# A change to a kernel

A Trainium2 kernel in raw Bass. Each change is traced through the code before it is run; then its result is given, and at the end why.

## The inputs

From the reference program:

~~~python
D_MODEL = 1024
BATCH = 1
SEQ = 512
DEPTH = 2
GRID_W = 64
CTX_LEN = 256
D_FF = 4 * D_MODEL
N_MOD = 6
MLA_HEADS = 8
QK_NOPE = 64
QK_ROPE = 32
QK_DIM = QK_NOPE + QK_ROPE
V_DIM = 64
MLA_WIDTH = MLA_HEADS * V_DIM
Q_LORA = 256
KV_LORA = 128
AXIS_DIM = QK_ROPE // 2
ROPE_THETA = 10000.0
Q_BLOCK = 128
SM_SCALE = 1.0 / math.sqrt(QK_DIM)
CONF_WIDTH = 256
CONF_K = 31
SC_WIDTH = 256
SC_K = 3
MIX_WIDTH = MLA_WIDTH + CONF_WIDTH + SC_WIDTH
Q_END = Q_LORA
KV_START = Q_END
KV_END = KV_START + KV_LORA
ROPE_END = KV_END + QK_ROPE
CONF_END = ROPE_END + 2 * CONF_WIDTH
IN_WIDTH = CONF_END + 3 * SC_WIDTH
EPS = 1e-6
DN_HEADS = 4
DN_DK = 128
DN_DV = 128
DN_CONV = 4
DN_CHUNK = 64
DN_WIDTH = DN_HEADS * DN_DV
POOL_WINDOWS = (2, 4, 8, 16)
POOL_GROUP = 128
POOL_WIDTH = POOL_GROUP * len(POOL_WINDOWS)
SA_HEADS = 4
SA_HEAD_DIM = 128
SA_WIDTH = SA_HEADS * SA_HEAD_DIM
IDX_HEADS = 4
IDX_DIM = 64
TOPK_MAX = 256
NORM_EPS = 1e-6
N_BRANCH = 3
BRANCH_WIDTH = 512
def setup_inputs(seed=0):
    out = dict(first_inputs(seed))
    for name, value in second_inputs(seed + 1).items():
        if name != "x":
            out[name + "_2"] = value
    return out
def setup_inputs(seed=0):
    import zlib
    import numpy as np
    out = dict(_drawn_inputs(seed))
    spreads = {}
    factors = {'g_q': 7.514,
     'conf_dw_b': 5.848,
     'conf_ln_g': 3.876,
     'conf_ln_b': 8.0,
     'norm_g_2': 3.262,
     'gate_b_2': 8.0,
     'dn_onorm_2': 8.0,
     'q_norm_2': 8.0,
     'k_norm_2': 8.0}
    for name, (base, spread) in spreads.items():
        noise = np.random.default_rng([zlib.crc32(name.encode()), seed]).standard_normal(out[name].shape)
        drawn = base * np.exp(spread * noise) if base else spread * noise
        out[name] = jnp.asarray(drawn.astype(out[name].dtype))
    for name, factor in factors.items():
        out[name] = (out[name] * factor).astype(out[name].dtype)
    return out
~~~

## The kernel

This version passes the check below. Parts that the changes do not touch are left out, as marked.

~~~python
import math
from contextlib import ExitStack
from itertools import chain
import numpy as np
import concourse.bass as bass
from concourse import mybir
L = 2
NH, QD = 8, 96
BIG = 1.0e30
SMALL = -3.0e38
MARK = -3.3e38
SM1 = 1.0 / math.sqrt(96.0)
SM2 = 128.0 ** -0.5
NR, NS, AHEAD = 3, 3, 2
F32, F32R = mybir.dt.float32, mybir.dt.float32r
ALU, ACT, AX = mybir.AluOpType, mybir.ActivationFunctionType, mybir.AxisListType
IN1 = {"cf": [(416, 928)], "zt": [(0, 416)], "sc": [(1184, 1696)], "sb": [(928, 1184)]}
# ... lines 18 to 20 left out
LAYER = {"c0": 0, "l0": 0, "c1": 1, "l1": 1, "mc0": 0, "ml0": 0, "ml1": 1}
def width(cols):
    return sum(b - a for a, b in cols)
def plan():
# ... lines 25 to 28 left out
    def mix(n):
        i = LAYER[n]
        for key in (("zt",) if n == "c1" else ("cf", "zt", "sc", "sb")):
            block((key, n), "w_in", (i,), 0, 8, IN1[key])
        if n != "c1":
            for h in range(2):
                out.append((("wq", n), "w_q_b", (i,), 0, 2, [(384 * h, 384 * h + 384)]))
        out.append((("wkv", n), "w_kv_b", (i,), 0, 1, [(0, 1024)]))
        if n != "c1":
            for h in range(2):
                for row in (512, 0):
                    block(("wo", n, h), "w_o", (i,), row, 4, [(512 * h, 512 * h + 512)])
    def mlp(n):
        i = LAYER[n]
# ... lines 43 to 47 left out
    mix("c0")
    mix("l0")
    mlp("mc0")
    mix("c1")
    mlp("ml0")
    mix("l1")
    mlp("ml1")
    for i in range(L):
# ... lines 56 to 59 left out
            for h in range(2):
                at = 5452 + 1024 * n + 512 * h
                block(("gate", i, n, h), "w_in_2", (i,), 0, 8, [(at, at + 512)])
                block(("br", i, n, h), "w_branch_2", (i, n), 0, 4, [(512 * h, 512 * h + 512)])
# ... lines 64 to 71 stand in the diff
COLS2 = [("norm_g_2", 8), ("gate_b_2", 24), ("conv_w_2", 48), ("dn_onorm_2", 1), ("pool_scale_2", 4)]
ROWS2 = [("a_log_2", 4), ("dt_bias_2", 4), ("q_norm_2", 128), ("k_norm_2", 128)]
def places(parts):
    at, out = 0, {}
# ... lines 76 to 82 left out
def constants():
    at, n = places(CONSTS)
# ... lines 85 to 90 left out
    put("ml", np.where(j < i, 0.0, -BIG))
    put("mu", np.where(i <= j, 0.0, -BIG))
    put("lev", np.stack([(i // (2 << s) == j // (2 << s)) & ((i >> s) % 2 == 1) & ((j >> s) % 2 == 0)
                         for s in range(7)], 1))
    put("tri", np.where(j <= i, 3.3e38, SMALL))
    put("cb", np.where(j <= i, 0.0, -BIG))
# ... lines 97 to 100 left out
    def tables(pos, dim):
        inv = (10000.0 ** (-np.arange(0, dim, 2, dtype=np.float64) / dim)).astype(np.float32)
        ang = (pos.astype(np.float32)[:, None] * inv[None, :]).astype(np.float64)
# ... lines 104 to 118 left out
class Signal:
    def __init__(self, handle):
        self.h, self.n, self.at, self.total = handle, 0, {}, 0
# ... lines 122 to 126 left out
    def landed(self, *events):
        self.n += 16
        for e in events:
            self.at[e] = self.n
        return 16
# ... lines 132 to 134 left out
    def wait_ge(self, sig, event):
        value = event if isinstance(event, int) else sig.at[event]
        if self.met.get(sig, 0) < value:
            self.met[sig] = value
            self.e.wait_ge(sig.h, value)
class Blank:
    def wait_ge(self, *a, **k):
        return self
    def then_inc(self, *a, **k):
        return self
# ... lines 145 to 147 left out
    def wait_ge(self, sig, event):
        return None
def run(steps):
    for _ in steps:
        pass
def weave(main, side, rate, late=0.0, finish=True):
    due, left = -rate * late, True
    for gap in main:
        due += rate if gap is None else 0.0
        n = gap or 0
        while due >= 1.0:
            due -= 1.0
            n += 1
        while left and n:
            left = next(side, "end") != "end"
            n -= 1
        yield gap
    if finish and left:
        run(side)
def onward(steps, n):
    for _ in range(n):
        next(steps)
    return steps
def then(steps, work, *args):
    yield from steps
# ... lines 173 to 178 left out
SIGNALS = ("loaded", "ctx", "inputs", "gemm", "turned", "product", "w_hi", "w_lo", "act", "dve", "pool", "out")
class Ctx:
    def __init__(self, nc, stack, srcs):
        self.nc, self.stack, self.src = nc, stack, srcs
        self.units = plan()
        self.of = {}
        for u, unit in enumerate(self.units):
            self.of.setdefault(unit[0], []).append(u)
        self.size = [u[4] * width(u[5]) for u in self.units]
        self.offs, at = [], 0
# ... lines 189 to 194 left out
        self.order, self.seen, self.where = [], set(), {}
        self.slot, self.pos, self.cut = {}, {}, []
# ... lines 197 to 202 left out
    def use(self, item):
        if item not in self.seen:
            self.seen.add(item)
            self.order.append(item)
    def settle(self):
        self.line = [u for kind, u in self.order if kind == "w"]
        self.pos = {u: n for n, u in enumerate(self.line)}
        self.cut = [u for u in self.line if not self.direct(u)]
        self.slot = {u: n for n, u in enumerate(self.cut)}
    def fetches(self):
        at = {item: n for n, item in enumerate(self.order)}
        def free(item):
            kind, u = item
            if kind == "m":
                old = self.mod_before(*u)
                n = -1 if old is None else at[("m", old)]
                return max(n, at[("w", self.of[("w2", "ml0", 3, 1)][-1])]) if u[0] == 1 and u[1] >= 6 else n
            n = self.pos[u] - NR
            if n < 0:
                return -1
            old = self.line[n]
            if self.direct(old):
                return at[("w", old)]
            return at[("w", next(w for w in self.line[max(n - AHEAD, 0):] if not self.direct(w)))]
        first = [("m", (0, g)) for g in range(4)]
        return sorted((item for item in self.order if item not in first), key=free)
    def raw(self, u):
        return self.RAW[self.pos.get(u, 0) % NR][:, 0:self.size[u]]
# ... lines 231 to 234 left out
    def turned_p(self, n, t):
        return self.WX[t % 2][self.slot.get(self.of[("wo", n, 0)][t // 2], 0) % NS]
    def turned_o(self, n):
        W = self.WX[0][self.slot.get(self.of[("wo", n, 0)][2], 0) % NS]
        return [W[:, 0:128], W[:, 128:256]]
    def last_read(self, u, part):
        key, n, h = (*self.units[u][0], 0, 0)[0:3]
        at = self.of[(key, n, h)].index(u) if key == "wo" and h == 0 else 4
        nt = 2 if n == "c0" else 4
        return (n, (NH - 1) * nt + 2 * at + part) if 2 * at + part < nt else None
    def s_of(self, u):
        return self.s_raw[self.pos.get(u, 0) % NR]
    def before_in_slot(self, u):
        n = self.slot[u] - NS
        return self.cut[n] if n >= 0 else None
# ... lines 250 to 255 left out
    def bank(self, key):
        return self.BK[self.where[key]]
    def pair(self, key):
        n = self.where[key]
        return self.PS[:, 512 * n:512 * n + 1024]
    def at(self, off, shape, dt=F32):
# ... lines 262 to 269 left out
    def memory(self):
# ... lines 271 to 284 left out
        (self.K, self.cols2, self.rows2, self.half, self.st, self.st2, self.hgb), a = self.row(
            a, [[128, NCC], [128, L, NC2], [128, L, NR2], [128, 16], [128, 64], [128, 64], [128, L, 24]])
        two = a
        (self.XC, self.cols1, self.SCV, self.TH, self.MODS, self.SA1, self.GP, self.LN, self.rs), a = self.row(
            a, [[128, 2, 1024], [128, L, NC1], [128, 8, 2], [128, 8, 2], [128, L, 48, 2], [128, L, 2, 8, 2],
                [128, L, 2, 8, 2], [128, L, 2, 256], [128, 16]])
# ... lines 291 to 294 left out
        self.MROW, mix = self.row(a, [[128, 128]] * 2)
        more, _ = self.row(mix, [[128, 8, 128]] * 4)
        self.RING += more
        (self.Z8, self.QTM, self.CV, self.S2), early = self.row(
            mix, [[128, 2048], [128, 4, 768], [128, 2, 512], [128, 2, 512]])
# ... lines 300 to 312 left out
        self.XN, self.TM = {"mix": xn0}, {"mix": tm}
        self.Y, self.ROW = {}, {}
        (self.Y["c0"], self.ROW["c0"]), _ = self.row(mix + 8192, [[128, 2, 1024], [128, 1024]])
        (x0, x1, tm), _ = self.row(one + 13056 + 4096, [[128, 512], [128, 512], [128, 1024]])
        self.XN["c1"], self.TM["c1"] = x0, tm
# ... lines 318 to 321 left out
        for n, off, T in (("mc0", mix, 256), ("ml0", ring, 512), ("ml1", ring, 512)):
# ... lines 323 to 361 left out
    def latent(self, n):
        if n == "c1":
# ... lines 364 to 366 left out
    def con(self, name):
        return self.K[:, self.CC[name][0]:self.CC[name][1]]
    def c1(self, name, i):
        return self.cols1[:, i, self.C1[name][0]:self.C1[name][1]]
# ... lines 371 to 374 left out
def prep_of(c, n):
# ... lines 376 to 379 left out
    i, m, s = LAYER[n], n[0] == "m", int(n.strip("m")[0] == "c")
    prev = {"c0": None, "l0": None, "mc0": "c0", "c1": "mc0", "ml0": "l0", "l1": "ml0", "ml1": "l1"}[n]
    read = {"c0": None, "l0": ("wo", "c0", 1), "mc0": ("wo", "l0", 1), "c1": ("w1", "ml0", 3, 1),
            "ml0": ("w1", "mc0", 3, 1), "l1": ("zt", "c1"), "ml1": ("wo", "l1", 1)}[n]
    return (c.XC if s else c.X, 2 if s else 4, lambda k: c.SA1[:, i, int(m), k, s:s + 1],
            lambda k: c.MODS[:, i, 24 * m + k, s:s + 1], n if m or n == "c1" else "mix", prev, read)
def pe_program(P, c):
    p = P.e
    loaded, gemm, turned, product = c.s["loaded"], c.s["gemm"], c.s["turned"], c.s["product"]
    w_hi, w_lo, act, dve, pool = c.s["w_hi"], c.s["w_lo"], c.s["act"], c.s["dve"], c.s["pool"]
    ident = c.con("ident")
    main, side = [4, 5, 6, 7], [4, 5, 6, 7]
# ... lines 392 to 396 left out
    def bank(ring, key, *freed, held=False):
        n = next(n for n in ring if n not in kept)
        ring.remove(n)
# ... lines 400 to 403 left out
        c.where[key] = n
        return c.BK[n]
    def done(*keys):
        for key in keys:
            kept.discard(c.where[key])
    def pair(ring, key, *freed):
        n = next(n for n in ring if n % 2 == 0 and n + 1 in ring)
        for m in (n, n + 1):
            ring.remove(m)
            ring.append(m)
            opened(m, freed)
        c.where[key] = n
# ... lines 416 to 420 left out
    def product_gemm(stage, mode, parts, T, w, tiles, ready, freed, first=0, banks=(0, 1, 2, 3)):
        aH, aL = parts
        nb = T // 128 if mode == "TM" else w // 128
        for kh, u in enumerate(c.of[stage]):
# ... lines 425 to 427 left out
            P.wait_ge(w_hi, ("cut", u))
            P.wait_ge(w_lo, ("cut", u))
            for k in range(2):
# ... lines 431 to 434 left out
                for b in range(nb):
                    if kk == 0:
                        opened(banks[b], freed(b))
                        c.where[(stage, b)] = banks[b]
# ... lines 439 to 451 left out
    def mods(i, lo, hi, ring):
        def turn(g):
            B = bank(ring, ("mt", i, g), (dve, ("mcol", i, g)))
            P.wait_ge(act, ("mrow", i, g))
            p.transpose(B[:, 0:98], c.MROW[g % 2][0:98, :], ident[0:98, 0:98]).then_inc(
                turned.h, turned.up(("mt", i, g)))
        for g in range(lo, hi):
            c.use(("m", (i, g)))
            slots = c.mod_slots(i, g)
            B = bank(ring, ("mod", i, g), (act, ("mrow", i, g)))
            P.wait_ge(dve, "scv")
            for q, n in enumerate(slots):
                P.wait_ge(c.s_mod[n], (i, 4 * g + q))
            for k in range(8):
                for q, n in enumerate(slots):
                    m = p.matmul(B[32 * q:32 * q + 2, 0:128], c.SCV[:, k, :], c.RING[n][:, k, :], start=k == 0,
                                 stop=k == 7)
            m.then_inc(product.h, product.up(("mod", i, g)))
            if g > lo:
                turn(g - 1)
            yield
        turn(hi - 1)
    def norm_rows():
        for i in range(L):
            B = bank(main, ("ln", i), (act, ("ln", i)))
            for j, name in enumerate(("conf_ln_g", "conf_ln_b")):
                for k in range(2):
                    at = 256 * j + 128 * k
                    m = p.matmul(B[:, at:at + 128], c.c1(name, i)[:, k:k + 1].to_broadcast([128, 128]), ident,
                                 start=True, stop=True)
            m.then_inc(product.h, product.up(("ln", i)))
    def turned_x(n, k, B):
        x, nt, scale, shift, scratch, prev, read = prep_of(c, n)
        turns([B[:, 128 * t:128 * t + 128] for t in range(nt)], [x[:, t, 128 * k:128 * k + 128] for t in range(nt)],
              ("pt", n, k))
    def prep(n):
        x, nt, scale, shift, scratch, prev, read = prep_of(c, n)
# ... lines 489 to 495 stand in the diff
        turned_x(n, 2, bank(main, ("pt", n, 2), (dve, ("pl", n, 2))))
        yield 0
        B = bank(main, ("rb", n), (act, ("rb", n)))
        P.wait_ge(pool, ("rstd", n))
        for t in range(nt):
            m = p.matmul(B[:, 128 * t:128 * t + 128], c.st[:, 8 + t:9 + t].to_broadcast([128, 128]), ident,
                         start=True, stop=True)
        m.then_inc(product.h, product.up(("rb", n)))
        yield 0
        yield 0
        for k in range(3, 11):
            if k == 3:
                c.where[("pt", n, k)] = c.where[("rb", n)]
                opened(c.where[("rb", n)], ((dve, ("pl", n, k)),))
                turned_x(n, k, c.bank(("pt", n, k)))
            elif k < 8:
                turned_x(n, k, bank(main, ("pt", n, k), (dve, ("pl", n, k))))
            yield 0
    def prepared(n):
        return lambda k: ((act, ("ph", n, k)), (dve, ("pl", n, k)))
    def row_of(n, i, m, s):
        Q = pair(main, ("row", n), (act, ("row", n)))
        P.wait_ge(pool, ("gp", i, m))
        for j in range(8):
            m_ = p.matmul(Q[:, 128 * j:128 * j + 128], c.GP[:, i, m, j, s:s + 1].to_broadcast([128, 128]), ident,
                          start=True, stop=True)
        m_.then_inc(product.h, product.up(("row", n)))
    def attention(n, nk, nt, tail):
# ... lines 524 to 526 left out
        def load_head(h):
            Q = pair(heads, ("head", n, h), (act, ("qt", n, h)), (dve, ("ktr", n, h, 0)))
            kept.add(c.where[("head", n, h)])
# ... lines 530 to 535 left out
        def load_rest(h):
# ... lines 537 to 540 left out
            opened(c.where[("head", n, h)], ((dve, ("kt", n, h)),))
# ... lines 542 to 612 left out
    def put(n, c0, t, ring):
        B = bank(ring, ("put", n, c0, t), (dve, ("ml", n, c0, t)))
        if c0:
            src = c.M1
            P.wait_ge(pool, ("m1", n, t))
            P.wait_ge(gemm, ("end", ("sb", n)))
        else:
            nt = 4 if n[0] == "l" else 2
            src = c.Z8[:, 512 * t:512 * t + 512]
            P.wait_ge(dve, ("at", n, t))
        turns([B[:, 128 * k:128 * k + 128] for k in range(4)], [src[:, 128 * k:128 * k + 128] for k in range(4)],
# ... lines 624 to 639 left out
    def mix(n):
# ... lines 641 to 643 left out
        rope, short = n[0] == "l", n == "c1"
# ... lines 645 to 647 left out
        if not short:
            yield from product_gemm(("cf", n), "FM", AT, T, 512, 8, ready,
                                    lambda b: ((act, ("cfu", n, b) if b < 2 else ("cfg", n, b)),))
            for k in range(2):
                c.where[("cvo", n, k)] = 4 + k
                opened(4 + k, ((dve, ("cv", n, k)),))
            main[:] = [6, 7]
# ... lines 655 to 660 left out
        ring = [2, 3, 0, 1] if short else main
# ... lines 662 to 666 left out
        if not short:
            yield from product_gemm(("sb", n), "FM", AT, T, 256, 8, ready, lambda b: ((dve, ("sb", n, b)),))
            us = c.of[("wq", n)]
# ... lines 670 to 675 left out
            main[:] = [4, 5, 6, 7]
# ... lines 677 to 685 left out
        u, = c.of[("wkv", n)]
# ... lines 687 to 734 left out
    def chunk(i, n, D, turn_of):
# ... lines 736 to 820 left out
        while turn_of[0] < n:
# ... lines 822 to 858 left out
    def pool_part(i):
# ... lines 860 to 864 left out
        u, = c.of[("pw", i)]
# ... lines 866 to 877 left out
    def delta_in(i, keys):
        for key in keys:
            yield from product_gemm((key, i), "FM", (c.AH, c.AL), 512, 512, 8, prepared(f"d{i}"), lambda b: (
                (dve, ("za", i, b)) if key == "za" else (act, ("u4", i, key, b)),))
            if key == "ka":
                B = bank(main, ("gc", i), (dve, ("gc", i)))
# ... lines 884 to 886 left out
    def turn_heads(i, key, TM):
        for h in range(4):
            B = bank(main, ("th", i, key, h), (act, ("th", i, key, h)))
# ... lines 890 to 892 left out
    def sparse_in(i):
# ... lines 894 to 899 left out
        for h in range(5):
            B = bank(main, ("ix", i, h), (act, ("ix", i, h)))
# ... lines 902 to 952 left out
    def layer(i):
        first = onward(prep(f"d{i}"), 5)
# ... lines 955 to 958 left out
        main[:] = [0, 1, 2, 3]
        side[:] = [4, 5, 6, 7]
        yield from weave(pool_part(i), delta(i), 0.48)
        main[:] = [4, 5, 6, 7]
        yield from sparse_in(i)
        main[:] = [0, 1, 2, 3]
        side[:] = [4, 5, 6, 7]
        yield from weave(gate_part(i), sparse(select, attend, i), 0.57)
        main[:] = [4, 5, 6, 7]
# ... lines 968 to 971 left out
            yield from product_gemm(("wout", i, h), "TM", (c.AH, c.AL), 512, 512, 8,
                                    lambda k: ((act, ("mrh", i, k)), (dve, ("mrl", i, k))),
                                    lambda b: ((dve, ("x", f"d{i}", h, b)),))
# ... lines 975 to 984 stand in the diff
    g = prep("l0")
    run(weave(project("c0"), both(rest, g, 4), 0.4))
    next(g)
    run(weave(mix("l0"), g, 0.5))
    rest = onward(weave(heads("l0"), mods(1, 0, 6, [6, 7]), 0.22), 4 * NH + 2)
    row_of("l0", 0, 0, 0)
    next(rest)
    g = prep("mc0")
    run(weave(project("l0"), both(rest, g, 4), 0.4))
    next(g)
    run(weave(mlp("mc0", prep("ml0"), 0.8), g, 0.5))
    run(mlp("ml0", prep("c1"), 0.4))
    keys = onward(mix("c1"), 9)
    g = onward(prep("l1"), 4)
# ... lines 999 to 1001 left out
    run(weave(mix("l1"), g, 0.5))
    rest = onward(weave(heads("l1"), mods(1, 6, 12, [6, 7]), 0.22), 4 * NH + 2)
    row_of("l1", 1, 0, 0)
    next(rest)
    run(weave(project("l1"), rest, 0.4))
    g = onward(prep("ml1"), 5)
# ... lines 1008 to 1018 left out
def lanes(chunk, c):
# ... lines 1020 to 1026 left out
    while left:
# ... lines 1028 to 1037 left out
        for _ in chosen:
            yield
def act_program(A, c):
    a = A.e
# ... lines 1042 to 1049 stand in the diff
                A.wait_ge(gemm, ("w", c.before_in_slot(w)))
            if c.last_read(w, 0):
                A.wait_ge(product, ("o", *c.last_read(w, 0)))
            if c.units[w][0][0] == "wo" and w == c.of[c.units[w][0]][2] and c.units[w][0][2] == 0:
                n = c.units[w][0][1]
                A.wait_ge(turned, ("ob", n, NH * (2 if n == "c0" else 4) - 1))
            A.wait_ge(c.s_of(w), ("raw", w))
            a.activation(c.hi(w), c.raw(w), ACT.Copy).then_inc(w_hi.h, w_hi.up(("cut", w)))
    def product_gemm(stage, nb, tiles, take):
        for kh, u in enumerate(c.of[stage]):
            cut(u)
# ... lines 1061 to 1066 left out
    def mods(i, lo, hi):
        for g in range(lo, hi):
            if 12 * i + g >= 2:
                A.wait_ge(turned, ("mt", *divmod(12 * i + g - 2, 12)))
            A.wait_ge(product, ("mod", i, g))
            a.activation(c.MROW[g % 2][0:98, :], c.bank(("mod", i, g))[0:98, 0:128], ACT.Copy).then_inc(
                act.h, act.up(("mrow", i, g)))
            yield
# ... lines 1075 to 1079 left out
    def prep(n):
        x, nt, scale, shift, scratch, prev, read = prep_of(c, n)
        T = 128 * nt
        junk = c.TM["c1" if n == "l1" else scratch]
        def high(k):
            B = c.bank(("pt", n, k))[:, 0:T]
            A.wait_ge(dve, ("pn", n, k))
# ... lines 1087 to 1095 stand in the diff
            elif prev:
                A.wait_ge(dve, ("x", prev, t))
            if t:
                A.wait_ge(act, ("ss", n, t - 1))
            a.activation(junk[:, :], x[:, t, :], ACT.Square, accum_out=c.st[:, t:t + 1]).then_inc(
                act.h, act.up(("ss", n, t)))
        yield 0
        yield 0
        A.wait_ge(product, ("rb", n))
        a.activation(c.XN[scratch][:, 0:T], c.bank(("rb", n))[:, 0:T], ACT.Copy).then_inc(act.h, act.up(("rb", n)))
        yield 0
        yield 0
        if read:
            A.wait_ge(gemm, ("end", read))
        high(0)
        for k in range(8):
            if k < 7:
                high(k + 1)
            yield 0
# ... lines 1115 to 1119 left out
    def attention(n, nk, nt, tail):
# ... lines 1121 to 1157 left out
        for u in range(n_u + 4):
# ... lines 1159 to 1166 left out
            if u == n_u:
                cut(c.of[("wq", n)][1])
            if u == n_u + 1:
                cut(*c.of[("wkv", n)])
# ... lines 1171 to 1201 left out
    def mix(n):
        i, nt = LAYER[n], 2 if n[0] == "c" else 4
        T = 128 * nt
        t_off = 0 if n[0] == "c" else 2
        short = n == "c1"
        z = c.latent(n)
        def cf(b):
            A.wait_ge(gemm, (("cf", n), b))
            if b < 2:
                a.activation(c.U[:, b, 15:15 + T], c.bank((("cf", n), b))[:, 0:T], ACT.Copy).then_inc(
                    act.h, act.up(("cfu", n, b)))
            else:
                a.activation(c.S2[:, b - 2, 0:T], c.bank((("cf", n), b))[:, 0:T], ACT.Tanh, scale=0.5).then_inc(
# ... lines 1215 to 1223 left out
        if not short:
            yield from product_gemm(("cf", n), 4, 8, cf)
# ... lines 1226 to 1239 left out
        for j in range(2 if short else 0, 3):
            g = c.c1("g_q", i)[:, j:j + 1] if j < 2 else c.c1("g_kv", i)
# ... lines 1242 to 1273 left out
    def mlp(n, ahead, rate):
# ... lines 1275 to 1309 left out
    def chunk(i, n, D, turn_of):
# ... lines 1311 to 1355 left out
        while turn_of[0] < n:
# ... lines 1357 to 1499 left out
    def layer(i):
# ... lines 1501 to 1508 left out
        first = onward(prep(f"d{i}"), 5)
# ... lines 1510 to 1519 left out
        for h in range(2):
            yield from product_gemm(("wout", i, h), 4, 8, lambda b: None)
    A.wait_ge(loaded, 48)
# ... lines 1523 to 1532 stand in the diff
    g = prep("l0")
    run(weave(project("c0"), both(rest, g, 4), 0.4))
    next(g)
    run(weave(mix("l0"), g, 0.5))
    rest = onward(weave(heads("l0"), mods(1, 0, 6), 0.22), 4 * NH + 2)
    row_of("l0")
    next(rest)
    g = prep("mc0")
    run(weave(project("l0"), both(rest, g, 4), 0.4))
    next(g)
    run(weave(mlp("mc0", prep("ml0"), 0.8), g, 0.5))
    run(mlp("ml0", prep("c1"), 0.4))
    keys = onward(mix("c1"), 9)
    g = onward(prep("l1"), 4)
# ... lines 1547 to 1549 left out
    run(weave(mix("l1"), g, 0.5))
    rest = onward(weave(heads("l1"), mods(1, 6, 12), 0.22), 4 * NH + 2)
    row_of("l1")
    next(rest)
    run(weave(project("l1"), rest, 0.4))
    g = onward(prep("ml1"), 5)
# ... lines 1556 to 1559 left out
def dve_program(V, c):
    v = V.e
    loaded, inputs, gemm, turned, product = c.s["loaded"], c.s["inputs"], c.s["gemm"], c.s["turned"], c.s["product"]
    act, dve, pool = c.s["act"], c.s["dve"], c.s["pool"]
    def product_gemm(stage, nb, tiles, take):
        for kh in range(len(c.of[stage])):
            for k in range(2):
                for b in range(nb):
                    if 2 * kh + k == tiles - 1:
                        take(b)
                    if b % 2:
# ... lines 1571 to 1580 stand in the diff
                turn(g - 1)
            yield
        turn(hi - 1)
    def prep(n):
        x, nt, scale, shift, scratch, prev, read = prep_of(c, n)
        T = 128 * nt
        def normed(k):
            B = c.bank(("pt", n, k))[:, 0:T]
            V.wait_ge(turned, ("pt", n, k))
            v.scalar_tensor_tensor(B, B, scale(k), c.XN[scratch][:, 0:T], ALU.mult, ALU.mult).then_inc(
                dve.h, dve.up(("pn", n, k)))
        def low(k):
            B, hi = c.bank(("pt", n, k))[:, 0:T], c.AH[:, k, 0:T].bitcast(F32)
            V.wait_ge(act, ("ph", n, k))
# ... lines 1595 to 1600 stand in the diff
        v.tensor_scalar(c.st[:, 8:8 + nt], c.st[:, 0:nt], 1.0 / 1024, 1e-6, ALU.mult, ALU.add).then_inc(
            dve.h, dve.up(("mean", n)))
        yield 0
        yield 0
        yield 0
# ... lines 1606 to 1612 stand in the diff
            if k < 7:
                normed(k + 1)
            low(k)
            yield 0
# ... lines 1617 to 1649 left out
    def attention(n, nk, nt, tail):
# ... lines 1651 to 1691 left out
        def back(u):
# ... lines 1693 to 1697 left out
            v.tensor_tensor(c.Z8[:, to:to + 128].rearrange("p (a n) -> p a n", a=2),
                            c.bank(("ob", n, u))[:, 0:128].rearrange("p (a n) -> p a n", a=2),
                            c.st[:, at:at + 2].unsqueeze(2).to_broadcast([128, 2, 64]), ALU.mult).then_inc(
                dve.h, dve.up(("o", n, u)))
        def finish(t):
            src = c.Z8[:, 512 * t:512 * t + 512]
            V.wait_ge(pool, ("ar", n, t))
            v.tensor_scalar(src, src, c.CST[:, t, 14:15], None, ALU.mult).then_inc(dve.h, dve.up(("at", n, t)))
# ... lines 1706 to 1743 left out
    def put(n, c0, t):
# ... lines 1745 to 1747 left out
        g = c.c1("g_branch", LAYER[n])[:, c0:c0 + 4].unsqueeze(2).to_broadcast([128, 4, 128])
# ... lines 1749 to 1766 left out
    def mix(n):
        i, nt = LAYER[n], 2 if n[0] == "c" else 4
        T = 128 * nt
        t_off, nk = (0, 2) if n[0] == "c" else (2, 6)
        rope, short = n[0] == "l", n == "c1"
        z = c.latent(n)
        co, si = (c.con(w).rearrange("p (t h c) -> p t h c", t=4, h=2) for w in ("r1c", "r1s"))
        def cf(b):
# ... lines 1775 to 1781 left out
        def conv():
            W = c.c1("conf_dw_w", i).rearrange("p (c k) -> p c k", c=2)
            V.wait_ge(pool, ("pad", n))
            for k in range(2):
                O = c.bank(("cvo", n, k))[:, 0:T]
                V.wait_ge(dve, ("cu", n, k))
                v.tensor_scalar(O, c.U[:, k, 0:T], W[:, k, 0:1], c.c1("conf_dw_b", i)[:, k:k + 1], ALU.mult,
# ... lines 1789 to 1794 left out
        def sc(b):
# ... lines 1796 to 1798 left out
            W = c.c1("sc_dw_w", i).rearrange("p (c k) -> p c k", c=2)
# ... lines 1800 to 1911 left out
    def chunk(i, n, D, turn_of):
# ... lines 1913 to 1956 left out
        for l in range(1, 7):
# ... lines 1958 to 1966 left out
            v.tensor_tensor(parts4(X, 0), dense(c.bank(("e", q, l))),
                            msk.unsqueeze(1).to_broadcast([128, 4, 64 // w, w]), ALU.mult).then_inc(
# ... lines 1969 to 2003 left out
    def decays(i):
# ... lines 2005 to 2016 left out
        v.tensor_tensor(gg, gg, c.EA[:, :].unsqueeze(1).to_broadcast([128, 4, 4]), ALU.mult).then_inc(
# ... lines 2018 to 2060 left out
    def to_branch(i, n, src, dst):
        for k in range(4):
            v.tensor_copy(dst[:, k, :], src[:, k, :]).then_inc(dve.h, dve.up(("brh", i, n, k)))
            yield
    def pool_part(i):
        def windows():
            P = c.con("pc").rearrange("p (g n) -> p g n", g=4)
            V.wait_ge(pool, ("pad", i))
            for b in range(4):
                U = c.YT[:, b, :]
                src, w = U, 1
                V.wait_ge(act, ("ub", i, b))
                for m in range(b + 1):
# ... lines 2074 to 2077 left out
                    src, w = dst, 2 * w
# ... lines 2079 to 2081 left out
                v.scalar_tensor_tensor(U[:, 32:528], src[:, 32:528], 1.0 / w, U[:, 32:528], ALU.mult,
                                       ALU.subtract).then_inc(dve.h, dve.up())
                v.tensor_tensor(src[:, 16:32], src[:, 16:32], P[:, b, :], ALU.mult).then_inc(dve.h, dve.up())
                V.wait_ge(dve, dve.n)
                v.tensor_tensor(U[:, 16:32], src[:, 16:32], U[:, 16:32], ALU.subtract).then_inc(
# ... lines 2087 to 2133 left out
    def normed(i, key, TM):
        rac, ras = (c.con(w).rearrange("p (t n) -> p t n", t=4) for w in ("rac", "ras"))
        g = c.r2({"kc": "k_norm_2", "qc": "q_norm_2"}[key], i).unsqueeze(1).to_broadcast([128, 4, 128])
# ... lines 2137 to 2144 left out
        def rotated(b):
            t = heads(b)
            V.wait_ge(dve, ("ng", i, key, b))
            rotate(t[:, :, 0:64], t[:, :, 64:128], t[:, :, 0:64], t[:, :, 64:128],
                   rac[:, b, :].unsqueeze(1).to_broadcast([128, 4, 64]),
                   ras[:, b, :].unsqueeze(1).to_broadcast([128, 4, 64]), [x[:, 0:4, :] for x in c.RT5],
# ... lines 2151 to 2168 left out
    def sparse_in(i):
        ric, ris = (c.con(w).rearrange("p (t n) -> p t n", t=4) for w in ("ric", "ris"))
        yield from weave(product_gemm(("vc", i), 4, 8, lambda b: None), normed(i, "qc", c.TMS[1]), 1.0)
        def index():
            for t in range(4):
                w = c.SM[:, t, 8:328].rearrange("p (h n) -> p h n", h=5)
                rotate(w[:, :, 0:32], w[:, :, 32:64], w[:, :, 0:32], w[:, :, 32:64],
                       ric[:, t, :].unsqueeze(1).to_broadcast([128, 5, 32]),
                       ris[:, t, :].unsqueeze(1).to_broadcast([128, 5, 32]), [x[:, :, 0:32] for x in c.RT5],
# ... lines 2178 to 2213 left out
    def attend(i, t):
        nk, cs, bias = 128 * (t + 1), slice(128 * t, 128 * t + 128), c.BIAS[t % 2]
        for hp in range(2):
# ... lines 2217 to 2236 left out
            v.tensor_tensor(c.O[:, 256 * hp:256 * hp + 256].rearrange("p (h n) -> p h n", h=2),
                            c.bank(("so", q))[:, 0:256].rearrange("p (h n) -> p h n", h=2),
                            ri.unsqueeze(2).to_broadcast([128, 2, 128]), ALU.mult).then_inc(dve.h, dve.up(("so", q)))
# ... lines 2240 to 2249 left out
    def layer(i):
# ... lines 2251 to 2255 left out
        first = onward(prep(f"d{i}"), 5)
# ... lines 2257 to 2271 left out
    v.memset(c.PS[:, :], 0.0).then_inc(dve.h, dve.up("cleared"))
    V.wait_ge(loaded, 48)
    V.wait_ge(act, "th")
# ... lines 2275 to 2291 stand in the diff
            w = c.c2(name, i)
            v.tensor_scalar(w, w, 0.5, None, ALU.mult).then_inc(dve.h, dve.up(("half", name, i)))
    rest = onward(weave(heads("l0"), mods(1, 0, 6), 0.22), 4 * NH + 2)
    next(rest)
    g = prep("mc0")
    run(weave(project("l0"), both(rest, g, 4), 0.4))
    next(g)
    run(weave(mlp("mc0", prep("ml0"), 0.8), then(g, residual, "l0"), 0.5))
    residual("mc0")
    run(mlp("ml0", prep("c1"), 0.4))
    residual("ml0")
    keys = onward(mix("c1"), 9)
    g = onward(prep("l1"), 4)
# ... lines 2305 to 2307 left out
    run(weave(mix("l1"), g, 0.5))
    rest = onward(weave(heads("l1"), mods(1, 6, 12), 0.22), 4 * NH + 2)
    next(rest)
    run(weave(project("l1"), rest, 0.4))
    residual("l1")
    g = onward(prep("ml1"), 5)
    run(weave(mlp("ml1", iter(()), 0.0), g, 0.5))
    residual("ml1")
    for i in range(L):
        run(layer(i))
def pool_program(G, c):
    g = e = G.e
# ... lines 2320 to 2327 stand in the diff
            G.wait_ge(c.s_of(w), ("raw", w))
            if c.before_in_slot(w) is not None:
                G.wait_ge(gemm, ("w", c.before_in_slot(w)))
            if c.last_read(w, 1):
                G.wait_ge(product, ("o", *c.last_read(w, 1)))
            g.tensor_tensor(c.lo(w), c.raw(w), c.hi(w).bitcast(F32), ALU.subtract).then_inc(w_lo.h, w_lo.up(("cut", w)))
    def product_gemm(stage, nb, tiles, take):
        for kh, u in enumerate(c.of[stage]):
            cut(u)
# ... lines 2337 to 2344 left out
        root(out, *events)
    def root(out, *events):
        G.wait_ge(pool, pool.n)
        g.tensor_tensor(out, out, c.half[:, 0:out.shape[-1]], ALU.pow).then_inc(pool.h, pool.up(*events))
# ... lines 2349 to 2355 stand in the diff
                e.tensor_scalar(sa, c.MODS[:, i, 24 * m + 8:24 * m + 16, :], 1.0, None, ALU.add).then_inc(
                    pool.h, pool.up(("sa1", i, m)))
                G.wait_ge(pool, ("sa1", i, m))
                e.tensor_tensor(sa, sa, gp, ALU.mult).then_inc(pool.h, pool.up(("sa", i, m)))
            if g % 6 == 5:
                gp = c.c1(("g_post_mix", "g_post_mlp")[m], i).unsqueeze(2).to_broadcast([128, 8, 2])
                G.wait_ge(dve, ("mcol", i, g))
                e.tensor_tensor(c.GP[:, i, m, :, :], c.MODS[:, i, 24 * m + 16:24 * m + 24, :], gp, ALU.mult).then_inc(
                    pool.h, pool.up(("gp", i, m)))
        for g in range(lo, hi):
            if g > lo:
                turn(g - 1)
            yield
        turn(hi - 1)
    def prep(n):
        x, nt, scale, shift, scratch, prev, read = prep_of(c, n)
        T = 128 * nt
        G.wait_ge(dve, ("mean", n))
        root(c.st[:, 8:8 + nt], ("rstd", n))
        yield 0
        yield 0
        yield 0
        yield 0
        for k in range(8):
            yield 0
# ... lines 2381 to 2388 left out
    def attention(n, nk, nt, tail):
# ... lines 2390 to 2394 left out
        for u in range(n_u + 4):
            if n_u - nt + 3 <= u < n_u + 3:
                finish(u - 3 - n_u + nt)
            if u == n_u:
                cut(c.of[("wq", n)][1])
            if u == n_u + 1:
                cut(*c.of[("wkv", n)])
            next(tail, None)
            yield
    def conv_tail(n, nt):
        LN = c.LN[:, LAYER[n], :, :]
        for t in range(nt):
# ... lines 2407 to 2413 left out
            G.wait_ge(act, ("ln", LAYER[n]))
# ... lines 2415 to 2432 left out
    def mix(n):
        nt = 2 if n[0] == "c" else 4
        T = 128 * nt
        rope, short = n[0] == "l", n == "c1"
        z = c.latent(n)
        co, si = (c.con(w).rearrange("p (t h c) -> p t h c", t=4, h=2) for w in ("r1c", "r1s"))
        if not short:
# ... lines 2440 to 2442 left out
            yield from product_gemm(("cf", n), 4, 8, lambda b: None)
# ... lines 2444 to 2469 left out
        if not short:
            yield from product_gemm(("sb", n), 2, 8, lambda b: None)
            for t in range(nt):
                if rope:
# ... lines 2474 to 2478 left out
                    rotate(w[:, :, :, 0, :], w[:, :, :, 1, :],
                           co[:, t, :, :].unsqueeze(1).to_broadcast([128, 8, 2, 8]),
                           si[:, t, :, :].unsqueeze(1).to_broadcast([128, 8, 2, 8]),
# ... lines 2482 to 2491 left out
    def mlp(n, ahead, rate):
# ... lines 2493 to 2496 left out
        for gr in range(4):
            for h in range(2):
                yield from product_gemm(("w1", n, gr, h), 4, 8, lambda b: None)
            yield from weave(down(gr), ahead, rate) if gr == 3 else down(gr)
    def bc(col):
        return col.unsqueeze(2).to_broadcast([128, 4, 128])
    def chunk(i, n, D, turn_of):
# ... lines 2504 to 2541 left out
        while turn_of[0] < n:
# ... lines 2543 to 2554 left out
    def to_branch(i, n, src, hi, lo):
        for k in range(4):
            G.wait_ge(dve, ("brh", i, n, k))
            g.tensor_tensor(lo[:, k, :], src[:, k, :], hi[:, k, :].bitcast(F32), ALU.subtract).then_inc(
# ... lines 2559 to 2573 left out
    def normed(i, key, TM):
        rac, ras = (c.con(w).rearrange("p (t n) -> p t n", t=4) for w in ("rac", "ras"))
        def rotated(b):
            t = TM[:, b, :].rearrange("p (h n) -> p h n", h=4)
            G.wait_ge(dve, ("ng", i, key, b))
            rotate(t[:, :, 0:64], t[:, :, 64:128], rac[:, b, :].unsqueeze(1).to_broadcast([128, 4, 64]),
                   ras[:, b, :].unsqueeze(1).to_broadcast([128, 4, 64]), [x[:, 0:4, :] for x in c.RT5],
# ... lines 2581 to 2591 left out
    def sparse_in(i):
        ric, ris = (c.con(w).rearrange("p (t n) -> p t n", t=4) for w in ("ric", "ris"))
        yield from weave(product_gemm(("vc", i), 4, 8, lambda b: None), normed(i, "qc", c.TMS[1]), 1.0)
        def index():
            for t in range(4):
                w = c.SM[:, t, 8:328].rearrange("p (h n) -> p h n", h=5)
                G.wait_ge(dve, ("ir", i, t - 1) if t else ("rot", i, "qc", 3))
                rotate(w[:, :, 0:32], w[:, :, 32:64], ric[:, t, :].unsqueeze(1).to_broadcast([128, 5, 32]),
                       ris[:, t, :].unsqueeze(1).to_broadcast([128, 5, 32]), [x[:, :, 0:32] for x in c.RT5],
# ... lines 2601 to 2625 left out
    def layer(i):
        first = onward(prep(f"d{i}"), 5)
# ... lines 2628 to 2640 left out
        for h in range(2):
            yield from product_gemm(("wout", i, h), 4, 8, lambda b: None)
    def delta(i):
# ... lines 2644 to 2655 stand in the diff
    run(weave(mix("l0"), then(steps, residual, "c0"), 0.5))
    rest = onward(weave(heads("l0"), mods(1, 0, 6), 0.22), 4 * NH + 2)
    next(rest)
    steps = prep("mc0")
    run(weave(project("l0"), both(rest, steps, 4), 0.4))
    next(steps)
    run(weave(mlp("mc0", prep("ml0"), 0.8), then(steps, residual, "l0"), 0.5))
    residual("mc0")
    run(mlp("ml0", prep("c1"), 0.4))
    residual("ml0")
    keys = onward(mix("c1"), 9)
    steps = onward(prep("l1"), 4)
    next(keys)
    next(steps)
    run(keys)
    run(weave(mix("l1"), steps, 0.5))
    rest = onward(weave(heads("l1"), mods(1, 6, 12), 0.22), 4 * NH + 2)
    next(rest)
    run(weave(project("l1"), rest, 0.4))
    residual("l1")
    steps = onward(prep("ml1"), 5)
    run(weave(mlp("ml1", iter(()), 0.0), steps, 0.5))
# ... lines 2678 to 2680 left out
def sp_program(S, c):
    s = S.e
    loaded, ctx, inputs = c.s["loaded"], c.s["ctx"], c.s["inputs"]
    gemm, product, out = c.s["gemm"], c.s["product"], c.s["out"]
    w_hi, w_lo, dve, act, pool = c.s["w_hi"], c.s["w_lo"], c.s["dve"], c.s["act"], c.s["pool"]
    src = c.src
    def fetch(u):
        n = c.pos[u] - NR
        old = c.line[n] if n >= 0 else None
        if old is not None and c.direct(old):
            S.wait_ge(product, ("used", old))
        elif old is not None:
            S.wait_ge(w_hi, ("cut", old))
            S.wait_ge(w_lo, ("cut", old))
        s.dma_start(c.raw(u), src["wbig"][c.offs[u]:c.offs[u] + 128 * c.size[u]].rearrange(
            "(p n) -> p n", p=128)).then_inc(c.s_of(u).h, c.s_of(u).landed(("raw", u)))
    def fetch_mod(i, g):
        if c.mod_before(i, g) is not None:
            S.wait_ge(product, ("mod", *c.mod_before(i, g)))
        if i == 1 and g >= 6:
            S.wait_ge(gemm, ("end", ("w2", "ml0", 3, 1)))
        for q, n in enumerate(c.mod_slots(i, g)):
            m = 48 * i + 4 * g + q
            s.dma_start(c.RING[n][:, :, :].rearrange("p k n -> p (k n)"),
                        src["wmod"][131072 * m:131072 * m + 131072].rearrange("(p n) -> p n", p=128)).then_inc(
# ... lines 2706 to 2719 stand in the diff
            fetch_mod(*item)
    S.wait_ge(dve, dve.total)
    S.wait_ge(act, act.total)
# ... lines 2723 to 2725 left out
    s.dma_start(src["out"].rearrange("b (t p) d -> p (b t) d", p=128), c.X[:, :, :]).then_inc(out.h, out.landed())
    S.wait_ge(out, 16)
def program(nc, a_wbig, a_wmod, a_x, a_ctx, a_cv, a_cols1, a_cols2, a_rows2, a_const, a_out):
    with ExitStack() as stack:
        c = Ctx(nc, stack, {"wbig": a_wbig, "wmod": a_wmod, "x": a_x, "ctx": a_ctx, "cv": a_cv, "cols1": a_cols1,
                            "cols2": a_cols2, "rows2": a_rows2, "const": a_const, "out": a_out})
        engines = ((pe_program, nc.tensor), (act_program, nc.scalar), (dve_program, nc.vector),
                   (pool_program, nc.gpsimd), (sp_program, nc.sync))
        for n, (steps, eng) in enumerate(engines):
            steps(Counting(Blank()), c)
# ... lines 2736 to 2739 left out
        for steps, eng in engines:
            steps(Lane(eng), c)
def pack(inputs):
    a = {k: np.asarray(v) for k, v in inputs.items()}
    def unit(u):
# ... lines 2745 to 2748 left out
        m = np.concatenate([m[row:row + 128 * tiles, c0:c1] for c0, c1 in cols], axis=1)
# ... lines 2750 to 2759 left out
    out = {
# ... lines 2761 to 2763 left out
        "ctx": tiled(a["ctx"], 2),
# ... lines 2765 to 2769 left out
        "const": constants(),
    }
    return {"in_" + k: np.ascontiguousarray(v) for k, v in out.items()}
def kernel(**inputs):
    import concourse.bacc as _bacc
    from concourse.bass_utils import run_bass_kernel_spmd as _run
    arrays = pack(inputs)
    nc = _bacc.Bacc("TRN2", target_bir_lowering=False, num_devices=1)
    args = [nc.dram_tensor(k, v.shape, mybir.dt.from_np(v.dtype), kind="ExternalInput").ap()
            for k, v in arrays.items()]
    args.append(nc.dram_tensor("out_0", (1, 512, 1024), mybir.dt.float32, kind="ExternalOutput").ap())
# ... lines 2781 to 2783 left out
~~~

## The check

Each version is built for the chip and then run in the instruction-level simulator with its race detector on. The run must end, and the outputs must be finite and agree with the reference within bounds. A version can fail by a data race, a semaphore race, a deadlock, NaN or inf, wrong values, a read of memory that it has not written, or a refusal by the build. The simulator fills memory that was never written with NaN and refuses most reads of bytes that still belong to an earlier tile. The race detector takes semaphore waits and drains, with what follows from them, as order. Queue order serves between TensorE's matmuls and transposes, except in the row-tile case below; on another engine it does not order a compute instruction's write after an earlier compute instruction's read, whatever the distance. It also counts as data races, when nothing orders them, two engines on one PSUM bank and 32-partition quadrant, reads included; two matmuls from different row tiles of one tiling mode into one bank and quadrant; and two Pool instructions in which different Q7 cores both read or both write the same 16 partitions, the cores being counted from each operand's start partition. A wait on an engine's compute instruction covers its earlier compute instructions. Most reads of SBUF or PSUM bytes last written under another tensor's name are refused, padding included.

## Change 1, to the kernel above

~~~diff
--- before.py
+++ after.py
@@ -64,8 +64,11 @@
         for h in range(2):
             block(("wout", i, h), "w_out_2", (i,), 0, 8, [(512 * h, 512 * h + 512)])
     return out
+def mod_group(g):
+    return g // 6 * 6 + (2, 3, 0, 1, 4, 5)[g % 6]
 def mod_plan(i):
-    return [("mod", "w_mod", (i,), 0, 8, [(128 * j, 128 * j + 128)]) for j in range(48)]
+    return [("mod", "w_mod", (i,), 0, 8, [(128 * j, 128 * j + 128)])
+            for g in range(12) for j in range(4 * mod_group(g), 4 * mod_group(g) + 4)]
 COLS1 = [("b_mod", 48), ("g_pre_mix", 8), ("g_post_mix", 8), ("g_pre_mlp", 8), ("g_post_mlp", 8),
          ("g_q", 2), ("g_kv", 1), ("conf_dw_w", 62), ("conf_dw_b", 2), ("conf_ln_g", 2), ("conf_ln_b", 2),
          ("sc_dw_w", 6), ("g_branch", 8)]
@@ -489,7 +492,7 @@
         if prev:
             P.wait_ge(dve, ("x", "d0", 1, nt - 1) if n == "d1" else ("x", prev, nt - 1))
         else:
-            P.wait_ge(*((c.s["ctx"], 16) if n == "c0" else (c.s["inputs"], 48)))
+            P.wait_ge(*((c.s["ctx"], 16) if n == "c0" else (c.s["inputs"], 64)))
         for k in range(2):
             turned_x(n, k, bank(main, ("pt", n, k), (dve, ("pl", n, k))))
         yield 0
@@ -975,10 +978,11 @@
     P.wait_ge(loaded, 48)
     P.wait_ge(dve, "cleared")
     norm_rows()
-    g = onward(prep("c0"), 2)
-    run(mods(0, 0, 4, [0, 1, 2, 3]))
-    onward(g, 3)
-    run(weave(weave(mix("c0"), mods(0, 4, 6, main), 0.06), g, 0.5))
+    g = onward(prep("c0"), 3)
+    run(mods(0, 0, 3, [0, 1, 2, 3]))
+    onward(g, 2)
+    main.remove(5)
+    run(weave(weave(weave(mix("c0"), mods(0, 3, 4, [5]), 0.34), mods(0, 4, 6, main), 0.06), g, 0.5))
     rest = onward(weave(heads("c0"), mods(0, 6, 12, [6, 7]), 0.4), 2 * NH + 2)
     row_of("c0", 0, 0, 1)
     next(rest)
@@ -1042,8 +1046,8 @@
     loaded, inputs, gemm, turned, product = c.s["loaded"], c.s["inputs"], c.s["gemm"], c.s["turned"], c.s["product"]
     w_hi, act, dve, pool = c.s["w_hi"], c.s["act"], c.s["dve"], c.s["pool"]
     upto = [0]
-    def cut(u):
-        while upto[0] < len(c.cut) and c.pos[c.cut[upto[0]]] <= c.pos[u] + AHEAD:
+    def cut(u, ahead=AHEAD):
+        while upto[0] < len(c.cut) and c.pos[c.cut[upto[0]]] <= c.pos[u] + ahead:
             w = c.cut[upto[0]]
             upto[0] += 1
             if c.before_in_slot(w) is not None:
@@ -1087,9 +1091,10 @@
             if shift is None:
                 a.activation(c.AH[:, k, 0:T], B, ACT.Copy).then_inc(act.h, act.up(("ph", n, k)))
             else:
+                A.wait_ge(dve, ("mcol", LAYER[n], 6 * int(n[0] == "m") + 2 + k // 4))
                 a.activation(c.AH[:, k, 0:T], B, ACT.Identity, bias=shift(k)).then_inc(act.h, act.up(("ph", n, k)))
         if n == "l0":
-            A.wait_ge(inputs, 48)
+            A.wait_ge(inputs, 64)
         for t in range(nt):
             if n == "d1":
                 A.wait_ge(dve, ("x", "d0", 1, t))
@@ -1523,10 +1528,11 @@
     a.activation(c.TH[:, :, :], c.SCV[:, :, :], ACT.Tanh, scale=0.5).then_inc(act.h, act.up("th"))
     norm_rows()
     A.wait_ge(c.s["ctx"], 16)
-    g = onward(prep("c0"), 2)
-    run(mods(0, 0, 4))
-    onward(g, 3)
-    run(weave(weave(mix("c0"), mods(0, 4, 6), 0.06), g, 0.5))
+    g = onward(prep("c0"), 3)
+    run(mods(0, 0, 3))
+    cut(c.of[("cf", "c0")][0], 0)
+    onward(g, 2)
+    run(weave(weave(weave(mix("c0"), mods(0, 3, 4), 0.34), mods(0, 4, 6), 0.06), g, 0.5))
     rest = onward(weave(heads("c0"), mods(0, 6, 12), 0.4), 2 * NH + 2)
     row_of("c0")
     next(rest)
@@ -1571,10 +1577,11 @@
                         yield
     def mods(i, lo, hi):
         def turn(g):
+            at = 4 * mod_group(g)
             V.wait_ge(turned, ("mt", i, g))
-            v.tensor_tensor(c.MODS[:, i, 4 * g:4 * g + 4, :],
+            v.tensor_tensor(c.MODS[:, i, at:at + 4, :],
                             c.bank(("mt", i, g))[:, 0:128].rearrange("p (a b) -> p a b", a=4)[:, :, 0:2],
-                            c.c1("b_mod", i)[:, 4 * g:4 * g + 4].unsqueeze(2).to_broadcast([128, 4, 2]),
+                            c.c1("b_mod", i)[:, at:at + 4].unsqueeze(2).to_broadcast([128, 4, 2]),
                             ALU.add).then_inc(dve.h, dve.up(("mcol", i, g)))
         for g in range(lo, hi):
             if g > lo:
@@ -1595,6 +1602,7 @@
             if shift is None:
                 m = v.tensor_tensor(c.AL[:, k, 0:T], B, hi, ALU.subtract)
             else:
+                V.wait_ge(dve, ("mcol", LAYER[n], 6 * int(n[0] == "m") + 2 + k // 4))
                 m = v.scalar_tensor_tensor(c.AL[:, k, 0:T], B, shift(k), hi, ALU.add, ALU.subtract)
             m.then_inc(dve.h, dve.up(("pl", n, k)))
         V.wait_ge(act, ("ss", n, nt - 1))
@@ -1606,7 +1614,6 @@
         V.wait_ge(act, ("rb", n))
         if n[0] != "d":
             V.wait_ge(pool, ("sa", LAYER[n], int(n[0] == "m")))
-            V.wait_ge(dve, ("mcol", LAYER[n], 6 * int(n[0] == "m") + 1))
         normed(0)
         yield 0
         for k in range(8):
@@ -2275,17 +2282,17 @@
     v.tensor_scalar(c.TH[:, :, :], c.TH[:, :, :], 0.5, 0.5, ALU.mult, ALU.add).then_inc(dve.h, dve.up("th"))
     V.wait_ge(dve, "th")
     v.tensor_tensor(c.SCV[:, :, :], c.SCV[:, :, :], c.TH[:, :, :], ALU.mult).then_inc(dve.h, dve.up("scv"))
-    g = onward(prep("c0"), 2)
-    run(mods(0, 0, 4))
-    onward(g, 3)
-    run(weave(weave(mix("c0"), mods(0, 4, 6), 0.06), g, 0.5))
+    g = onward(prep("c0"), 3)
+    run(mods(0, 0, 3))
+    onward(g, 2)
+    run(weave(weave(weave(mix("c0"), mods(0, 3, 4), 0.34), mods(0, 4, 6), 0.06), g, 0.5))
     rest = onward(weave(heads("c0"), mods(0, 6, 12), 0.4), 2 * NH + 2)
     next(rest)
+    V.wait_ge(inputs, 64)
     g = prep("l0")
     run(weave(project("c0"), both(rest, g, 4), 0.4))
     next(g)
     run(weave(mix("l0"), then(g, residual, "c0"), 0.5))
-    V.wait_ge(inputs, 48)
     for i in range(L):
         v.tensor_scalar(c.hgb[:, i, :], c.c2("gate_b_2", i), 0.5, None, ALU.mult).then_inc(dve.h, dve.up("hgb"))
         for name in ("conv_w_2", "dn_onorm_2", "pool_scale_2"):
@@ -2320,8 +2327,8 @@
     loaded, inputs, gemm, turned, product = c.s["loaded"], c.s["inputs"], c.s["gemm"], c.s["turned"], c.s["product"]
     w_hi, w_lo, act, dve, pool = c.s["w_hi"], c.s["w_lo"], c.s["act"], c.s["dve"], c.s["pool"]
     upto = [0]
-    def cut(u):
-        while upto[0] < len(c.cut) and c.pos[c.cut[upto[0]]] <= c.pos[u] + AHEAD:
+    def cut(u, ahead=AHEAD):
+        while upto[0] < len(c.cut) and c.pos[c.cut[upto[0]]] <= c.pos[u] + ahead:
             w = c.cut[upto[0]]
             upto[0] += 1
             G.wait_ge(w_hi, ("cut", w))
@@ -2349,7 +2356,7 @@
     def mods(i, lo, hi):
         def turn(g):
             m = g // 6
-            if g % 6 == 3:
+            if g % 6 == 1:
                 sa = c.SA1[:, i, m, :, :]
                 gp = c.c1(("g_pre_mix", "g_pre_mlp")[m], i).unsqueeze(2).to_broadcast([128, 8, 2])
                 G.wait_ge(dve, ("mcol", i, g))
@@ -2644,12 +2651,14 @@
         yield from lanes(lambda n, D, turn_of: chunk(i, n, D, turn_of), c)
     g.memset(c.half[:, :], -0.5).then_inc(pool.h, pool.up("half"))
     G.wait_ge(loaded, 48)
-    steps = onward(prep("c0"), 2)
-    run(mods(0, 0, 4))
-    onward(steps, 3)
-    run(weave(weave(mix("c0"), mods(0, 4, 6), 0.06), steps, 0.5))
+    steps = onward(prep("c0"), 3)
+    run(mods(0, 0, 3))
+    cut(c.of[("cf", "c0")][0], 0)
+    onward(steps, 2)
+    run(weave(weave(weave(mix("c0"), mods(0, 3, 4), 0.34), mods(0, 4, 6), 0.06), steps, 0.5))
     rest = onward(weave(heads("c0"), mods(0, 6, 12), 0.4), 2 * NH + 2)
     next(rest)
+    G.wait_ge(inputs, 64)
     steps = prep("l0")
     run(weave(project("c0"), both(rest, steps, 4), 0.4))
     next(steps)
@@ -2706,14 +2715,20 @@
                 c.s_mod[n].h, c.s_mod[n].landed((i, 4 * g + q)))
     s.dma_start(c.SCV[:, :, :], src["cv"]).then_inc(loaded.h, loaded.landed())
     s.dma_start(c.cols1[:, :, :], src["cols1"]).then_inc(loaded.h, loaded.landed())
-    s.dma_start(c.K[:, :], src["const"]).then_inc(loaded.h, loaded.landed())
+    s.dma_start(c.K[:, 0:128], src["const"][:, 0:128]).then_inc(loaded.h, loaded.landed())
     s.dma_start(c.XC[:, :, :], src["ctx"]).then_inc(ctx.h, ctx.landed())
-    for g in range(4):
+    for g in range(3):
         fetch_mod(0, g)
+    rest = c.fetches()
+    for kind, item in rest[0:2]:
+        fetch(item)
+    fetch_mod(0, 3)
+    fetch(rest[2][1])
+    s.dma_start(c.K[:, 128:], src["const"][:, 128:]).then_inc(inputs.h, inputs.landed())
     s.dma_start(c.cols2[:, :, :], src["cols2"]).then_inc(inputs.h, inputs.landed())
     s.dma_start(c.rows2[:, :, :], src["rows2"]).then_inc(inputs.h, inputs.landed())
     s.dma_start(c.X[:, :, :], src["x"]).then_inc(inputs.h, inputs.landed())
-    for kind, item in c.fetches():
+    for kind, item in rest[3:]:
         if kind == "w":
             fetch(item)
         else:
~~~

### Trace

1. Hunks in order.
- `mod_group`/`mod_plan`: slot group g now holds column group (2,3,0,1,4,5)[g%6].
- PE `prep`: `inputs` wait 48 to 64.
- PE main: `prep("c0")` runs 3 steps before `mods(0,0,3)`; `main.remove(5)`; group 3 is woven into `mix("c0")` on ring [5] at 0.34.
- ACT `cut`: `ahead` parameter.
- ACT `high`: new wait on `mcol`; `inputs` 64.
- ACT main: same order, plus `cut(cf c0 [0], 0)`.
- DVE `turn`: writes `MODS` at `4*mod_group(g)`.
- DVE `low`: new wait on `mcol`; the old `mcol` +1 wait is removed.
- DVE main: same order; `inputs` 64 moved before `prep("l0")`.
- Pool: `cut` parameter; `SA1` built at g%6==1; `inputs` 64 added; early cut.
- SP: `K` split into 0:128 (`loaded`) and 128: (`inputs`); fetches reordered.

2. Permutation. Slot groups 0,1 write `MODS` columns 8:16, which Pool reads as `24*m+8:24*m+16` after `wait_ge(dve, ("mcol", i, g))` at g=1 or 7; that wait covers g-1. Slot groups 2,3 write columns 0:4 and 4:8. `shift(k)` reads column 24m+k and waits on group 6m+2+k//4: k=0..3 gives 2, k=4..7 gives 3. Groups 4,5 are unmoved. `b_mod` uses the same `at`. The removed DVE wait guarded the shift, and `low` now carries its own. The indices agree.

3. Semaphores. `inputs` has four DMAs, total 64, and all printed waits use 64. `loaded` keeps three DMAs, 48. `fetches` excludes mod groups 0..3; its first three items have `pos - NR < 0`, so `free` is -1 and they are weights with no wait. Is group 4 among them? Its `free` depends on `mod_before`, which is left out; weights cf units 0..2 are used first in `order` and the sort is stable, so `rest[0:3]` are weights either way. `fetch_mod(0, 3)` precedes the waits that need it.

4. Weave count for group 3. `mods(0,3,4)` has step A (matmuls on PE, `mrow` copy on ACT, nothing on DVE) and step B (`turn(3)` on PE and DVE). `product_gemm` for cf with T=256, FM, w=512 has nb=4, 8 tiles; the DVE version yields at each odd b, so 2 yields per k tile, 16 in all. Inner `due`: 0.34, 0.68, 1.02 at gap 3 (step A), then 0.36, 0.70, 1.04 at gap 6 (step B). The outer weave at 0.5 advances `g` at gaps 2, 4, 6, and so on, after the inner work of the same gap.

5. Prep position after 5 steps. ACT: yields 1,2, `rb` copy, yields 3,4, then `high(0)`, `high(1)`, yield 5. Side step s issues `high(s+1)`, so `high(4)` comes at gap 6. DVE: three yields, `normed(0)`, yield 4, `normed(1)`, `low(0)`, yield 5. Side step s issues `normed(s+1)`, `low(s)`: gap 6 gives `turn(3)`, then `normed(4)`, `low(3)`; `low(4)` at gap 8. So `("mcol",0,3)` is issued on DVE before `low(4)` waits on it, and no self-wait blocks.

6. Is there a cycle around group 3? PE after 5 steps has turned k=0,1,2 and built `rb`; side steps give k=3 at gap 2, k=4 at gap 4, k=5 at gap 6. PE order: tile 0 (needs ph0, pl0), turn 3, half of tile 1, mod 3 matmuls at gap 3, turn 4, tile 2, `turn(3)` at gap 6. That transpose waits on ACT `mrow 3`, issued at ACT gap 3 after `high(2)`; `high(2)` needs `pn 2`, issued at DVE gap 2. ACT `mrow 3` waits `("mt",0,1)` and `("mod",0,3)`, both earlier on PE. DVE `turn(3)` waits `mt 3`, which follows tile 2, which needs `pl 2` from DVE gap 4. ACT `high(4)` waits `mcol 3` and `pn 4`, both at DVE gap 6. All edges point backward. The ACT `cut` waits inside `product_gemm` concern earlier gemm units; the slot lines are left out.

7. `rb` moved before the mods. PE `rb` waits on Pool `rstd`, which waits on DVE `mean`, which waits on ACT `ss`; each is in step 1 of its prep and none waits on a mod. ACT copies `rb` in step 3, before `mods`. The cut `ahead=0` waits on raw unit 0, fetched before `fetch_mod(0,3)` without waits.

8. Banks. `norm_rows` takes 4 and 5, so `main` = [6,7,4,5]. pt0 takes 6, pt1 takes 7, pt2 takes 4, `rb` takes 5; `main` returns to [6,7,4,5], and `remove(5)` leaves [6,7,4]. This rotation was identical before. Who else holds bank 5? At k==3: `c.where[("pt", n, k)] = c.where[("rb", n)]`, so pt3 is forced into bank 5 at gap 2 with `opened(5, (dve, ("pl", n, 3)))`. At gap 3, `bank([5], ("mod",0,3), ...)` opens bank 5 again. The body of `opened` is left out; by its use it waits for the previous holder's release events, here `("pl","c0",3)`.

9. Does that wait resolve? PE at gap 3 waits on `pl 3`. By step 5, `low(3)` is issued at DVE gap 6, after `turn(3)`, which waits `("mt",0,3)`. `mt 3` is a PE transpose after the mod 3 matmuls, which are blocked on `pl 3`. That would be a cycle, so the PE step count needs a recheck.

10. Recount of PE prep. Yield 1 after pt0, pt1. pt2, yield 2. `rb`, yield 3. Bare yield 4. Loop k=3: pt3, yield 5. So step 6 was off by one: pt3 is issued inside `onward(g, 2)`, and the side steps give k=4 at gap 2, k=5 at gap 4, k=6 at gap 6. pt3 still sits in bank 5 with release `pl 3` when the mod 3 matmuls open it at gap 3. The finding of step 8 stands.

11. Recount of DVE. `mean`, yields 1,2,3; `normed(0)`, yield 4; k=0: `normed(1)`, `low(0)`, yield 5. Gaps 2, 4, 6 run k=1, 2, 3. The outer `weave` receives gap 6 only after the inner weave has run its side step, so `turn(3)` precedes `low(3)`. Recheck of 0.34: after gap 3, 1.02-1 = 0.02; gaps 4,5,6 give 0.36, 0.70, 1.04. Step B is at gap 6. A second cycle also forms: PE blocked at gap 3 has issued only half of tile 1, and ACT `mrow 3` at gap 3 waits `("mod",0,3)` ahead of `high(3)` at gap 4; `low(3)` waits `("ph",n,3)`. So `pl 3` needs `ph 3`, which queues behind `mrow 3`, which needs the blocked matmuls. This cycle does not depend on the gap-6 tie.

12. Do leading yields in `mix` shift this? Lines 641 to 643 and 645 to 647 are left out. A `None` gap advances both weaves equally; an integer gap n advances both sides n steps, which brings step A earlier still relative to `high(3)`. `high(3)` needs two side steps, step A needs `due` 1.0 at a third gap, before the fourth. `mrow 3` stays ahead.

13. `K[:, 128:]` now lands with `inputs`; readers during `heads("c0")` on PE or ACT would be unguarded, but those lines are left out, and they come later.

14. Weighing. Permutation, counts and fetch order close. The bank 5 reuse gives the loop PE mod 3, DVE `pl 3`, ACT `ph 3`, ACT `mrow 3`, PE mod 3, on every schedule, early in `mix("c0")`. Without the release wait it would be a race on bank 5 instead. A deadlock is expected first.

Verdict before the run: it deadlocks (chance of passing: 6 in 100).

### Result

The version deadlocked.

~~~text
DeadlockException: Deadlock detected!
simulate(): machine quiescent with 11 timeline(s) still parked — deadlock:
  Core 0: PE waits for DVE, DVE waits for PE.
  Core 0: PE is stuck at I-393 (EventSemaphore, just before kernel.py:470): s_dve (Sem109) is 14 and must be >= 17. DVE I-20297 (TensorTensor, kernel.py:1582) would add 1, but DVE is stuck at it; 2439 more instructions would add to it.
  Core 0: DVE is stuck at I-20297 (TensorTensor, kernel.py:1582): s_turned (Sem104) is 8 and must be >= 10. PE I-434 (Matmult, kernel.py:422) would add 1, but comes 41 instructions after I-393, where PE is stuck; 451 more instructions would add to it.
  Core 0: ACT is stuck at I-16649 (Activation, kernel.py:1076): s_product (Sem105) is 6 and must be >= 7. PE I-426 (Matmult, kernel.py:470) would add 1, but comes 33 instructions after I-393, where PE is stuck; 458 more instructions would add to it.
  Core 0: PL is stuck at I-25268 (EventSemaphore, just before kernel.py:2340): s_w_hi (Sem106) is 3 and must be >= 4. ACT I-16654 (Activation
~~~

## Trying a fix

Steps 8 to 11 found it. PE waits for `s_dve` 17, `pl 3`; DVE holds 14, `pl 2`, stuck in `turn(3)`; ACT waits for `product` 7, `mod 3`. Group 3 needs a bank released earlier: bank 7, freed by `pl 1`, count 12. Bank 5 returns to `main`.

~~~diff
--- before.py
+++ after.py
@@ -982,6 +982,6 @@
     run(mods(0, 0, 3, [0, 1, 2, 3]))
     onward(g, 2)
-    main.remove(5)
-    run(weave(weave(weave(mix("c0"), mods(0, 3, 4, [5]), 0.34), mods(0, 4, 6, main), 0.06), g, 0.5))
+    main.remove(7)
+    run(weave(weave(weave(mix("c0"), mods(0, 3, 4, [7]), 0.34), mods(0, 4, 6, main), 0.06), g, 0.5))
     rest = onward(weave(heads("c0"), mods(0, 6, 12, [6, 7]), 0.4), 2 * NH + 2)
     row_of("c0", 0, 0, 1)
~~~

`main` becomes [6, 4, 5]: pt4, pt5, pt6 and pt7 take 6, 4, 5 and 6, waiting for `pl 0`, `pl 2`, `pl 3` and `pl 4`. PE issues `turn(3)` before pt6, so `pl 3` can follow on DVE. Banks 4 and 5 are drained before `cvo` opens them. The remaining risk is a hidden fault, chiefly an early reader of `K[:, 128:]` or the new fetch order in left-out lines. Chance of passing: 85 in 100.

The patched version passed the check.

The run confirms that bank 7 ends the loop; the patched version was not run on a chip. The patch cures the fault: group 3 now waits for `pl 1`, which DVE issues before `turn(3)`; the stalled run had passed its count, 14 against 12. It gives up some slack: pt5 waits for `pl 2` instead of `pl 1`, and pt6 for `pl 3` instead of `pl 2`. The tries' bank order rests on left-out lines of `bank` and `opened`. The pass alone does not prove every hunk.

## Why change 1 failed

The rule comes from the code and the message: opening a bank waits for its last holder's release, so that release must not be queued behind work that needs the new holder.

Before the change, these lines were protected because group 3 ran on `[0, 1, 2, 3]` before pt3 entered the bank of `rb`.

A chip would hang too (not run): the Trainium skill's "PSUM — Partial Sum Buffer" states that the ScalarE and VectorE queues are strict FIFO.

The trace in hindsight. The verdict was right. Steps 8, 9 and 11 decided it.

Step 6, "side steps give k=3 at gap 2": false; pt3 is issued inside `onward(g, 2)`, and gaps 2, 4, 6 give k=4, 5, 6 (corrected in step 10). "All edges point backward" omitted the wait on pl3. Step 8, "bank 5 at gap 2", repeats the slip.

Step 8 inferred the left-out `opened`; the stall before the group 3 matmuls bears it out. Step 12 rested on left-out lines, and the message's counts agree with its gaps. Step 13's split `K` load stands unchanged in the patched version, where the race detector did not object.

To carry over. When a task is given a PSUM bank, find the bank's last holder, including one set by aliasing `c.where`, and check that neither its release nor anything that the release waits for is queued behind an instruction that waits for the task.
